# A change to a kernel

A Trainium2 kernel in raw Bass. Each change is traced through the code before it is run; then its result is given, and at the end why.

## The inputs

From the reference program:

~~~python
D_MODEL = 2048
BATCH = 1
SEQ = 256
DEPTH = 1
DEC_BATCH = 8
DEC_SEQ = 16
PAST_LEN = 256
CHUNK = 64
D_POOL = D_MODEL // 4
POOL_WINDOWS = (2, 4, 8, 16)
N_POOL_GROUPS = len(POOL_WINDOWS)
POOL_GROUP = D_POOL // N_POOL_GROUPS
POOL_HIST = max(POOL_WINDOWS) - 1
D_ATTN = D_MODEL - D_POOL
HEAD_DIM = 64
V_DIM = 2 * HEAD_DIM
N_HEADS = D_ATTN // V_DIM
ROT_DIM = HEAD_DIM // 4
ROPE_THETA = 500000.0
Q_BLOCK = 128
D_IN = D_POOL + 3 * D_ATTN
PEER_HEADS = 8
N_KEYS = 128
N_EXPERTS = N_KEYS * N_KEYS
D_KEY = 256
D_HALF = D_KEY // 2
PEER_TOPK = 16
PEER_BLOCK = 128
EPS = 1e-6
kernel_name = "hybrid_pool_diffattn_peer_stream_step"
_drawn_inputs = setup_inputs
def setup_inputs(seed: int = 0) -> dict:
    key = jax.random.key(seed)
    ks = jax.random.split(key, 24)
    f32 = jnp.float32
    nrm = lambda k, shp: jax.random.normal(k, shp, f32)
    return {
        "x_prompt": nrm(ks[0], (BATCH, SEQ, D_MODEL)),
        "x_sample": nrm(ks[1], (DEC_BATCH, DEC_SEQ, D_MODEL)),
        "cache_k": nrm(ks[2], (DEPTH, DEC_BATCH, PAST_LEN, N_HEADS, 2, HEAD_DIM)),
        "cache_v": nrm(ks[3], (DEPTH, DEC_BATCH, PAST_LEN, N_HEADS, V_DIM)),
        "state_pool": nrm(ks[4], (DEPTH, DEC_BATCH, POOL_HIST, D_POOL)),
        "norm1_g": 1.0 + 0.02 * nrm(ks[5], (DEPTH, D_MODEL)),
        "w_in": nrm(ks[6], (DEPTH, D_MODEL, D_IN)) * D_MODEL ** -0.5,
        "w_pool": nrm(ks[7], (DEPTH, N_POOL_GROUPS, POOL_GROUP, POOL_GROUP)) * POOL_GROUP ** -0.5,
        "pool_scale": 1.0 + 0.02 * nrm(ks[8], (DEPTH, D_POOL)),
        "q_norm_g": 1.0 + 0.02 * nrm(ks[9], (DEPTH, HEAD_DIM)),
        "k_norm_g": 1.0 + 0.02 * nrm(ks[10], (DEPTH, HEAD_DIM)),
        "lambda_q1": 0.1 * nrm(ks[11], (DEPTH, HEAD_DIM)),
        "lambda_k1": 0.1 * nrm(ks[12], (DEPTH, HEAD_DIM)),
        "lambda_q2": 0.1 * nrm(ks[13], (DEPTH, HEAD_DIM)),
        "lambda_k2": 0.1 * nrm(ks[14], (DEPTH, HEAD_DIM)),
        "subln_g": 1.0 + 0.02 * nrm(ks[15], (DEPTH, V_DIM)),
        "w_out": nrm(ks[16], (DEPTH, D_MODEL, D_MODEL)) * D_MODEL ** -0.5,
        "norm2_g": 1.0 + 0.02 * nrm(ks[17], (DEPTH, D_MODEL)),
        "w_pq": nrm(ks[18], (DEPTH, D_MODEL, PEER_HEADS * D_KEY)) * D_MODEL ** -0.5,
        "sub_keys": nrm(ks[19], (DEPTH, 2, N_KEYS, D_HALF)) * D_HALF ** -0.5,
        "u_tab": nrm(ks[20], (DEPTH, N_EXPERTS, D_MODEL)) * D_MODEL ** -0.5,
        "v_tab": nrm(ks[21], (DEPTH, N_EXPERTS, D_MODEL)) * PEER_HEADS ** -0.5,
    }
def setup_inputs(seed=0):
    import zlib
    import numpy as np
    out = dict(_drawn_inputs(seed))
    spreads = {}
    factors = {'pool_scale': 50.08, 'q_norm_g': 2.983, 'subln_g': 36.058, 'norm2_g': 19.117}
    for name, (base, spread) in spreads.items():
        noise = np.random.default_rng([zlib.crc32(name.encode()), seed]).standard_normal(out[name].shape)
        drawn = base * np.exp(spread * noise) if base else spread * noise
        out[name] = __import__('jax').numpy.asarray(drawn.astype(out[name].dtype))
    for name, factor in factors.items():
        out[name] = (out[name] * factor).astype(out[name].dtype)
    return out
~~~

## The kernel

This version passes the check below. Parts that the changes do not touch are left out, as marked.

~~~python
import math
from contextlib import ExitStack
import numpy as np
import concourse.bass as bass
from concourse import mybir
P = 128
D = 2048
KC = D // P
SEQ, DEC_B, DEC_S, PAST = 256, 8, 16, 256
NT = (SEQ + DEC_B * DEC_S) // P
T = NT * P
DPOOL, DATT, HEADS, HD, VD = 512, 1536, 12, 64, 128
NG = 3
HG = HEADS // NG
GW = HG * VD
HIST = 15
PH, TOPK, NKEY = 8, 16, 128
EPS = 1e-6
LAM_INIT = 0.8 - 0.6 * math.exp(-0.3)
QS = HD ** -0.5
NEG = -3.0e38
W = 512
KQ = 4
TB = 16
NTB = T // TB
N_WIN, N_WOUT, N_WPQ = 40, 16, 16
BASE_POOL = 36
BASE_WOUT = N_WIN
BASE_WPQ = BASE_WOUT + N_WOUT
BASE_U = BASE_WPQ + N_WPQ
BASE_V = BASE_U + P
N_PARTS = 18
U_ROUTE = NT * N_PARTS
U_DENSE = 4 * (NTB // 2)
U_REST = P - U_ROUTE - U_DENSE
C_ID, C_IOTA, C_ROPE, C_PM, C_SM, C_SEL, C_CV, C_INV = 0, 128, 256, 304, 368, 608, 736, 738
C_END = C_INV + 64 + 6
def constants():
    c = np.zeros((P, C_END), np.float32)
    c[:, C_ID:C_ID + P] = np.eye(P, dtype=np.float32)
    c[:, C_IOTA:C_IOTA + P] = np.arange(P, dtype=np.float32)
    inv = np.float32(500000.0) ** (-np.arange(0, 16, 2, dtype=np.float32) / np.float32(16))
    pos = np.concatenate([np.arange(SEQ), PAST + np.arange(P) % DEC_S]).astype(np.float32)
    ang = (pos[:, None] * inv[None, :].astype(np.float32)).astype(np.float32)
    rope = np.stack([np.cos(ang), np.sin(ang)], 1).astype(np.float32)
    c[:, C_ROPE:C_PM] = rope.reshape(NT, P, 16).transpose(1, 0, 2).reshape(P, 48)
    c[0:64, C_PM:C_SM] = NEG
    c[:, C_SM:C_SEL] = NEG
    c[:, C_SM + 112:C_SM + 128] = 0.0
    for h in range(HG):
        for m in range(2):
            for q in range(DEC_S):
                c[32 * h + 16 * m + q, C_SEL + 32 * h + q] = 1.0
            c[32 * h + 16 * m:32 * h + 16 * m + 16, C_CV + m] = 1.0
    for g in range(4):
        w = 2 ** (g + 1)
        c[:, C_INV + 16 * g:C_INV + 16 * g + 16] = 1.0 / np.minimum(np.arange(16) + 1, w)
    return c
def hybrid_layer(nc, I, O):
    F32, F32R, U32 = mybir.dt.float32, mybir.dt.float32r, mybir.dt.uint32
    ALU, ACT, AX = mybir.AluOpType, mybir.ActivationFunctionType, mybir.AxisListType
    ds = bass.ds
    ctx = ExitStack()
    with ctx:
        ctx.enter_context(nc.allow_non_contiguous_dma(reason="small vectors"))
        KB = 1024
        base = (nc.sbuf_base + 63) // 64 * 64
        arena = ctx.enter_context(nc.sbuf_tensor("arena", [P, 207 * 256], F32, align_bytes=64))
        def at(name, kb, shape, dt=F32):
            return nc.alloc_sbuf_tensor_at(name, shape, dt, offset=base + int(kb * KB))
        xTh = at("xT_hi", 0, [P, KC, T], F32R)
        xTl = at("xT_lo", 24, [P, KC, T], F32R)
        ringH = at("ring_hi", 48, [P, 2, D], F32R)
        ringL = at("ring_lo", 64, [P, 2, D], F32R)
# ... lines 75 to 78 left out
        MX, WK = 101.5, 149.5
# ... lines 80 to 106 left out
        qk = at("qk", WK, [P, 2, NT, GW])
        vs = at("v_new", WK + 12, [P, NT, GW])
        kc = at("k_cache", WK + 18, [P, 2, 2, GW])
        vc = at("v_cache", WK + 26, [P, 2, 2, GW])
# ... lines 111 to 121 left out
        qTs = at("qT_sample", WK + 54, [P, HG, P])
        kTn = at("kT_new", WK + 56, [P, HG, P])
        UP = 528
# ... lines 125 to 158 left out
        psum = ctx.enter_context(nc.psum_tensor("banks", [P, 8, 512], F32))
        bank = [psum[:, i, :] for i in range(8)]
        pS = [psum[:, 1:3, 0:P], psum[:, 1:3, P:3 * P]]
        Gd = nc.dram_tensor("g_dense", (NTB, P, P * TB), F32, kind="Internal").ap()
        Ad = nc.dram_tensor("a_dense", (P, P, T), F32, kind="Internal").ap()
        names = {}
        def sem(n):
            names[n] = ctx.enter_context(nc.semaphore(n))
            return names[n]
# ... lines 168 to 171 left out
        hi_done, lo_done, split_used = sem("hi_done"), sem("lo_done"), sem("split_used")
# ... lines 173 to 175 left out
        proj_ready, proj_free = sem("proj_ready"), sem("proj_free")
        q_sq, q_ss, q_rt, qk_ready = sem("q_sq"), sem("q_ss"), sem("q_rt"), sem("qk_ready")
        kv_stored = sem("kv_stored")
        sT, sTe = sem("s_T"), sem("s_Te")
        p_tr, p_qkT, p_S, p_mx, p_exp, p_W, p_WT, p_WTe, p_o, p_oe = (sem("p_" + x) for x in "tr qkT S mx exp W WT WTe o oe".split())
        cache_in = [sem("cache_in0"), sem("cache_in1")]
        s_q, s_kt, s_kTe, s_S, s_mx, s_exp, s_M, s_w, s_we, s_o, s_oe = (sem("s_" + x) for x in "q kt kTe S mx exp M w we o oe".split())
        o_sq, o_ss, o_rt, o_n, o_t, o_hi, o_lo = (sem("o_" + x) for x in "sq ss rt n t hi lo".split())
        pl_in, pl_zero, pl_tr, pl_up, pl_d, pl_mm, pl_hi, pl_lo = (sem("pl_" + x) for x in "in zero tr up d mm hi lo".split())
# ... lines 185 to 198 left out
        ident = cst[:, C_ID:C_ID + P]
        iota = cst[:, C_IOTA:C_IOTA + P]
        u_v = I["u_tab"][0].rearrange("(r i q) (a d) -> a i q r d", r=4, i=32, q=P, a=4)
        v_v = I["v_tab"][0].rearrange("(p q) d -> p q d", q=P)
        def wait_block(eng, t, blk, n_last):
            if t < NT - 1:
                eng.wait_ge(proj_ready, blk * 2 + (t + 1))
            else:
                eng.wait_ge(split_used, n_last + 3)
        block = ctx.enter_context(nc.Block())
        @block.sync
        def _(sp):
            def load(n, slot, parts, free):
                sp.wait_ge(free[0], free[1])
                for dst, src in parts:
                    sp.dma_start(dst, src).then_inc(raw_ready[slot], 16)
            def weight_step(n, slot, w, kq, cols):
                load(n, slot, [(raw[:, slot, k * W:(k + 1) * W], w[(kq * KQ + k) * P:(kq * KQ + k + 1) * P, cols])
                               for k in range(KQ)], (lo_done, n + 1))
# ... lines 218 to 241 left out
            for dh in range(2):
                with sp.Fori(0, 8) as it:
                    for s in range(8):
# ... lines 245 to 253 left out
                        i2 = it * 16 + 2 * s
                        sp.dma_start(at_[:, slot, :, :], Ad[ds(i2, 2), :, :].rearrange("q p t -> p q t")).then_inc(a_in[slot], 16)
                        load(n, slot, [(raw[32 * a:32 * a + 32, slot, :].rearrange("p (q d) -> p q d", q=2),
                                        v_v[32 * a:32 * a + 32, ds(i2, 2), dh * 1024:(dh + 1) * 1024]) for a in range(4)],
# ... lines 258 to 266 left out
        def _(pool):
            pool.sem_inc(g_free, 2)
            pool.sem_inc(a_free, 2)
            def loop_wait(sem, value, signal=pool_passed):
                pool.wait_ge(sem, value)
                pool.sem_inc(signal, 1)
            pool.wait_ge(tr_free, 12)
            with pool.Fori(0, NG) as g:
                for b in range(DEC_B):
                    j = b % 2
                    loop_wait(s_o, g * 8 + (b + 1))
                    for t, src in ((kc, "cache_k"), (vc, "cache_v")):
                        v = I[src][0, b] .rearrange("(c p) h e -> p c (h e)", p=P) if src == "cache_v" else \
                            I[src][0, b].rearrange("(c p) h m e -> p c (h m e)", p=P)
                        pool.dma_start(t[:, j, :, :], v[:, :, ds(g * GW, GW)]).then_inc(cache_in[j], 16)
                    if b == 1:
                        loop_wait(qk_ready, g * 2 + 2)
                        loop_wait(proj_free, g * 9 + (3 + 9))
                        kp = O["k_prompt"][0, 0].rearrange("s h m e -> s (h m e)")
                        vp = O["v_prompt"][0, 0].rearrange("s h e -> s (h e)")
                        ks = O["k_sample"][0].rearrange("b s h m e -> (b s) (h m e)")
                        vv = O["v_sample"][0].rearrange("b s h e -> (b s) (h e)")
                        for t in range(2):
                            pool.dma_start(kp[t * P:(t + 1) * P, ds(g * GW, GW)], qk[:, 1, t, :]).then_inc(kv_stored, 16)
                            pool.dma_start(vp[t * P:(t + 1) * P, ds(g * GW, GW)], vs[:, t, :]).then_inc(kv_stored, 16)
                        pool.dma_start(ks[:, ds(g * GW, GW)], qk[:, 1, 2, :]).then_inc(kv_stored, 16)
                        pool.dma_start(vv[:, ds(g * GW, GW)], vs[:, 2, :]).then_inc(kv_stored, 16)
            pool.wait_ge(proj_free, 3 + 30)
            pool.dma_start(O["pool_prompt"][0, 0], ptok[P - HIST:P, 1, :]).then_inc(pool_out, 16)
            for b in range(DEC_B):
                pool.dma_start(O["pool_sample"][0, b], ptok[16 * b + 1:16 * b + 16, 2, :]).then_inc(pool_out, 16)
            def store_gelu(m, k):
                loop_wait(gelu_done, m + 3)
                pool.dma_start(Ad[ds(m, 1), :, :].rearrange("o p x -> (o p) x"), aout[:, k, :]).then_inc(a_store[k], 16)
            def stored_gelu(mp):
                for k in range(2):
                    loop_wait(a_store[k], mp * 16 + 16, a_free)
# ... lines 304 to 321 left out
        def _(act):
            A = nc.scalar.activation
# ... lines 324 to 338 left out
            def split_hi(n, slot, src=None):
                if src is None:
                    act.wait_ge(raw_ready[slot], n * 32 + (64 - 32 * (slot % 2)))
                act.wait_ge(split_used, n + 1)
                A(ringH[:, slot, :], raw[:, slot, :], ACT.Copy).then_inc(hi_done, 1)
            def norm_part(p, src, ready):
                for t in range(NT):
                    act.wait_ge(*ready(t))
                    A(junk[:, :], src[:, t, :], ACT.Square, accum_out=ssx[:, t:t + 1]).then_inc(n_sq, 1)
                    act.wait_ge(n_sq, p * 3 + t + 1)
                A(rtx, ssx, ACT.Sqrt, scale=1.0 / D, bias=epsv).then_inc(n_rt, 1)
                for t in range(NT):
                    for q in range(4):
                        n = p * 12 + t * 4 + q
                        act.wait_ge(tr_ready, n + 1)
                        A(xTh[:, 4 * q:4 * q + 4, t * P:(t + 1) * P],
                          bank[3 + q][:, :].rearrange("p (k t) -> p k t", k=4), ACT.Copy).then_inc(tr_hi, 1)
            act.wait_ge(S_const, 16 * 9)
            act.wait_ge(z_done, 1)
            act.wait_ge(lam_a, 1)
            A(lame, lamin[:, 0:2], ACT.Exp).then_inc(lam_b, 1)
            norm_part(0, xin, lambda t: (x_in[t], 16))
            with act.Fori(0, NG) as g:
                def evac_block(blk):
                    dst = qk[:, blk, :, :] if blk < 2 else vs[:, :, :]
                    for t in range(NT):
                        wait_block(act, t, g * 3 + blk, g * 12 + (4 * blk + 3))
                        A(dst[:, t, :], bank[t][:, :], ACT.Copy).then_inc(proj_free, 1)
                for s in range(12):
                    split_hi(g * 12 + s, s % 2)
                    m = s // 4 - 1
                    if s in (4, 8):
                        evac_block(m)
                        act.wait_ge(proj_free, g * 9 + (3 + 3 * m + 3))
                        A(sq[:, m * 3 * GW:(m + 1) * 3 * GW], qk[:, m, :, :].rearrange("p b c -> p (b c)"), ACT.Square).then_inc(q_sq, 1)
                    if s in (5, 9):
                        act.wait_ge(q_ss, g * 2 + (m + 1))
                        A(rt48[:, 24 * m:24 * m + 24], ss48[:, 24 * m:24 * m + 24], ACT.Sqrt, scale=1.0 / HD, bias=epsv).then_inc(q_rt, 1)
                evac_block(2)
                act.wait_ge(sT, g * 2 + 2)
                A(qTs[:, :, :].rearrange("p h t -> p (h t)"), bank[6][:, :], ACT.Copy).then_inc(sTe, 1)
                A(kTn[:, :, :].rearrange("p h t -> p (h t)"), bank[7][:, :], ACT.Copy).then_inc(sTe, 1)
                def p_evac(h):
                    act.wait_ge(p_tr, g * 4 + (h + 1))
                    A(qkT[:, h % 2, :], bank[0][:, :], ACT.Copy).then_inc(p_qkT, 1)
                def p_exps(m):
                    qt = m % 2
                    nk = P * (qt + 1)
                    act.wait_ge(p_mx, g * 8 + (m // 2 * 2 + 2))
                    for c in range(2):
                        last = A(pP[:, qt, c, 0:nk], pS[qt][:, c, :], ACT.Exp,
                                 scale=QS, bias=pst[:, qt, 2 + c:3 + c], accum_out=pst[:, qt, 4 + c:5 + c])
                    last.then_inc(p_exp, 1)
                def p_wev(m):
                    nkt = m % 2 + 1
                    act.wait_ge(p_WT, g * 8 + (m + 2))
                    A(WTp[:, 0:nkt, :].rearrange("p a b -> p (a b)"), bank[3][:, 0:nkt * P], ACT.Copy).then_inc(p_WTe, 1)
                def p_oev(m):
                    act.wait_ge(p_o, g * 8 + (m + 1))
                    A(oall[:, m, :], bank[3][:, 0:P], ACT.Copy).then_inc(p_oe, 1)
                def s_kev(b):
                    act.wait_ge(s_kt, g * 8 + (b + 1))
                    for i in range(2):
                        last = A(kTc[:, b % 2, 2 * i:2 * i + 2, :].rearrange("p h k -> p (h k)"), bank[4 + i][:, :], ACT.Copy)
                    last.then_inc(s_kTe, 1)
                p_evac(0)
                s_kev(0)
                p_exps(0)
                p_exps(1)
                for b in range(DEC_B):
# ... lines 409 to 418 left out
                    act.wait_ge(s_w, g * 8 + (b + 2))
                    A(wTs[:, :, :].rearrange("p a b -> p (a b)"), bank[7][:, 0:384], ACT.Copy).then_inc(s_we, 1)
                    p_oev(b)
                    act.wait_ge(s_o, g * 8 + (b + 3))
                    A(oall[:, 8 + b, :], bank[7][:, 0:P], ACT.Copy).then_inc(s_oe, 1)
                    if next_head:
                        p_exps(b + 1)
                        p_exps(b + 2)
                act.wait_ge(s_oe, g * 8 + 9)
                act.wait_ge(p_oe, g * 8 + 9)
                A(sq[:, 0:D], oall[:, :, :].rearrange("p a b -> p (a b)"), ACT.Square).then_inc(o_sq, 1)
                act.wait_ge(o_ss, g + 1)
                A(ro16, so16, ACT.Sqrt, scale=1.0 / VD, bias=epsv).then_inc(o_rt, 1)
                for i in range(4):
                    act.wait_ge(o_t, g * 4 + (i + 1))
                    if i < 2:
                        A(mixTh[:, ds(g * 4 + (4 + 2 * i), 2), 0:SEQ], bank[3 + i][:, :].rearrange("p (h t) -> p h t", h=2),
                          ACT.Copy, scale=subg).then_inc(o_hi, 1)
                    else:
                        for b in range(4):
# ... lines 439 to 441 left out
                                     ACT.Copy, scale=subg)
                        last.then_inc(o_hi, 1)
                act.wait_ge(kv_stored, g * 96 + 96)
            for kq in range(4):
                split_hi(BASE_POOL + kq, kq % 2)
            act.wait_ge(o_lo, 13)
            act.wait_ge(kv_stored, NG * 96)
            act.dma_start(hist[0:DEC_B * HIST, :], I["state_pool"][0].rearrange("b j c -> (b j) c")).then_inc(pl_in, 16)
            act.dma_start(wpl[:, :, :], I["w_pool"][0].rearrange("g c d -> c g d")).then_inc(pl_in, 16)
            for t in range(NT):
                wait_block(act, t, 9, BASE_POOL + 3)
                A(ptok[:, t, :], bank[t][:, :], ACT.Copy).then_inc(proj_free, 1)
            split_hi(BASE_WOUT, 0)
            split_hi(BASE_WOUT + 1, 1)
            act.wait_ge(pl_zero, 1)
            for gg in range(4):
                act.wait_ge(pl_tr, gg + 1)
                A(ub[:, gg, 16:272], bank[3 + gg][:, 0:256], ACT.Copy)
                A(ub[:, gg, 272:528].rearrange("p (b s) -> p b s", b=8)[:, :, 16:32],
                  bank[3 + gg][:, 256:384].rearrange("p (b s) -> p b s", b=8), ACT.Copy).then_inc(pl_up, 1)
            act.wait_ge(pl_tr, 5)
            for gg in range(4):
# ... lines 464 to 480 left out
            def score_evac(nb):
                for t in range(NT):
                    act.wait_ge(sc_rdy, nb * 3 + t + 1)
                    A(scores[:, t, nb * W:(nb + 1) * W], bank[4 + t][:, :], ACT.Copy).then_inc(sc_ev, 1)
# ... lines 485 to 497 left out
            def u_hi(m, k):
                act.wait_ge(u_turn, m + 3)
                act.wait_ge(split_used, m + (BASE_U + 1))
                A(ringH[:, k, :].rearrange("p (b r i) -> p r b i", b=KC, r=4),
                  uT[:, k, :].rearrange("p (r b i) -> p r b i", r=4, b=KC), ACT.Copy).then_inc(hi_done, 1)
            def gelu(m, k):
                act.wait_ge(split_used, m + (BASE_U + 3))
                act.wait_ge(a_free, m + 1)
                A(aout[:, k, :], bank[k][:, 0:T], ACT.Gelu_apprx_tanh).then_inc(gelu_done, 1)
# ... lines 507 to 550 left out
        def _(dve):
            V = nc.vector
            def drain():
                dve.drain()
            def refined_rsqrt(r, root, total, tmp, n):
                V.reciprocal(r, root)
                V.tensor_scalar(total, total, 1.0 / n, EPS, ALU.mult, ALU.add)
                drain()
                V.tensor_tensor(tmp, r, r, ALU.mult)
                drain()
                V.tensor_tensor(tmp, tmp, total, ALU.mult)
                drain()
                V.tensor_scalar(tmp, tmp, -0.5, 1.5, ALU.mult, ALU.add)
                drain()
                V.tensor_tensor(r, r, tmp, ALU.mult)
                drain()
# ... lines 567 to 584 left out
            def split_lo(n, slot):
                dve.wait_ge(hi_done, n + 1)
                V.tensor_tensor(ringL[:, slot, :], raw[:, slot, :], ringH[:, slot, :].bitcast(F32), ALU.subtract).then_inc(lo_done, 1)
            def norm_part(p, src, gain):
                dve.wait_ge(n_rt, p + 1)
                refined_rsqrt(rrx, rtx, ssx, nwt[:, 0:3], D)
                dve.wait_ge(*gain)
                def scaled(t):
                    if t == 2:
                        dve.wait_ge(tr_ready, p * 12 + 4)
                    if p == 0:
                        V.scalar_tensor_tensor(out=xs[:, t % 2, :], in0=src[:, t, :], scalar=rrx[:, t:t + 1], in1=gbc[:, :],
                                               op0=ALU.mult, op1=ALU.mult).then_inc(xs_ready, 1)
                    else:
                        for a in range(4):
                            last = V.scalar_tensor_tensor(
                                out=xs[:, t % 2, :].rearrange("p (b a j) -> p a b j", b=KC, a=4)[:, a, :, :],
                                in0=src[:, t, a * 512:(a + 1) * 512].rearrange("p (b j) -> p b j", b=KC), scalar=rrx[:, t:t + 1],
                                in1=gbc[:, a * 512:(a + 1) * 512].rearrange("p (b j) -> p b j", b=KC),
                                op0=ALU.mult, op1=ALU.mult)
                        last.then_inc(xs_ready, 1)
                def lo(t):
                    for q in range(4):
                        n = p * 12 + t * 4 + q
                        dve.wait_ge(tr_hi, n + 1)
                        V.tensor_tensor(xTl[:, 4 * q:4 * q + 4, t * P:(t + 1) * P],
                                        bank[3 + q][:, :].rearrange("p (k t) -> p k t", k=4),
                                        xTh[:, 4 * q:4 * q + 4, t * P:(t + 1) * P].bitcast(F32), ALU.subtract).then_inc(tr_free, 1)
                scaled(0)
                scaled(1)
                lo(0)
                scaled(2)
                lo(1)
                lo(2)
            norm_part(0, xin, (g_in1, 16))
            dve.wait_ge(tr_free, 12)
            with dve.Fori(0, NG) as g:
                rope = cst[:, C_ROPE:C_PM].rearrange("p (t c e) -> p t c e", t=NT, c=2)
                tmp = sq[:, 0:4 * 192].rearrange("p (k t h e) -> p k t h e", k=4, t=NT, h=8)
                for s in range(12):
                    split_lo(g * 12 + s, s % 2)
                    m = s // 4 - 1
                    c24 = slice(24 * m, 24 * m + 24)
# ... lines 628 to 650 left out
                def p_max(m):
                    qt = m % 2
                    nk = P * (qt + 1)
                    dve.wait_ge(p_S, g * 4 + (m // 2 + 1))
                    s2 = pS[qt]
                    V.tensor_tensor(s2[:, :, nk - 64:nk], s2[:, :, nk - 64:nk], pm.unsqueeze(1).broadcast_to([P, 2, 64]), ALU.add)
                    drain()
                    V.tensor_reduce(pst[:, qt, 0:2], s2[:, :, 0:nk], AX.X, ALU.max)
                    drain()
                    V.tensor_scalar(pst[:, qt, 2:4], pst[:, qt, 0:2], -QS, None, ALU.mult).then_inc(p_mx, 1)
# ... lines 661 to 673 left out
                def q_diag(b):
                    dve.wait_ge(s_S, g * 8 + (b + 1))
                    V.tensor_copy(qcur[0:64, :, 0:16], qTs[0:64, :, 16 * b:16 * b + 16])
                    V.tensor_copy(qcur[64:128, :, 16:32], qTs[64:128, :, 16 * b:16 * b + 16]).then_inc(s_q, 1)
                def s_max(b):
                    dve.wait_ge(s_S, g * 8 + (b + 2))
                    V.tensor_tensor(bank[6][:, 256:384], bank[6][:, 256:384], cst[:, C_SM + 112 - 16 * b:C_SM + 240 - 16 * b], ALU.add)
                    drain()
                    V.tensor_reduce(sst[:, 0:1], bank[6][:, 0:384], AX.X, ALU.max)
                    drain()
                    V.tensor_scalar(sst[:, 1:2], sst[:, 0:1], -QS, None, ALU.mult).then_inc(s_mx, 1)
                V.memset(qcur[:, :, :], 0.0)
                drain()
                dve.wait_ge(sTe, g * 2 + 2)
                q_diag(0)
                p_max(0)
# ... lines 690 to 699 left out
                    if b % 2 == 1 and b + 1 < DEC_B:
                        p_max(b + 1)
                        p_max(b + 2)
                dve.wait_ge(o_sq, g + 1)
                V.tensor_reduce(so16, sq[:, 0:D].rearrange("p (a e) -> p a e", e=VD), AX.X, ALU.add).then_inc(o_ss, 1)
                dve.wait_ge(o_rt, g + 1)
                refined_rsqrt(rn16, ro16, so16, nwt[:, 0:16], VD)
                V.tensor_scalar(rn16, rn16, 1.0 - LAM_INIT, None, ALU.mult)
                drain()
                V.tensor_tensor(oall[:, :, :], oall[:, :, :], rn16.unsqueeze(2).broadcast_to([P, 16, VD]), ALU.mult).then_inc(o_n, 1)
                for i in range(4):
                    dve.wait_ge(o_hi, g * 4 + (i + 1))
                    if i < 2:
                        mh = mixTh[:, ds(g * 4 + (4 + 2 * i), 2), 0:SEQ]
                        ml = mixTl[:, ds(g * 4 + (4 + 2 * i), 2), 0:SEQ]
                        V.scalar_tensor_tensor(out=ml, in0=bank[3 + i][:, :].rearrange("p (h t) -> p h t", h=2), scalar=subg,
                                               in1=mh.bitcast(F32), op0=ALU.mult, op1=ALU.subtract).then_inc(o_lo, 1)
                    else:
                        for b in range(4):
                            c0 = SEQ + 16 * (4 * (i - 2) + b)
                            last = V.scalar_tensor_tensor(
                                out=mixTl[:, ds(g * 4 + 4, 4), c0:c0 + 16],
                                in0=bank[3 + i][:, b * P:(b + 1) * P].rearrange("p (h t) -> p h t", h=4)[:, :, 0:16], scalar=subg,
                                in1=mixTh[:, ds(g * 4 + 4, 4), c0:c0 + 16].bitcast(F32), op0=ALU.mult, op1=ALU.subtract)
                        last.then_inc(o_lo, 1)
            for kq in range(4):
                split_lo(BASE_POOL + kq, kq % 2)
            dve.wait_ge(kv_stored, NG * 96)
            dve.wait_ge(o_lo, 13)
            V.memset(ub[:, :, :], 0.0).then_inc(pl_zero, 1)
            split_lo(BASE_WOUT, 0)
# ... lines 731 to 755 left out
            def add_residual(nb):
                for t in range(NT):
                    wait_block(dve, t, 10 + nb, BASE_WOUT + 4 * nb + 3)
                    hs = hh[:, t, nb * W:(nb + 1) * W]
                    V.tensor_tensor(hs, bank[t][:, :], hs, ALU.add).then_inc(h_done, 1)
# ... lines 761 to 770 left out
            def turn(m, k):
                dve.wait_ge(raw_ready[k], m * 32 + (64 * (BASE_U // 2 + 1) - 32 * k))
                dve.wait_ge(lo_done, m + (BASE_U + 1))
                V.transpose(uT[:, k, :], raw[:, k, :]).then_inc(u_turn, 1)
            def u_lo(m, k):
                dve.wait_ge(hi_done, m + (BASE_U + 1))
                V.tensor_tensor(ringL[:, k, :].rearrange("p (b r i) -> p r b i", b=KC, r=4),
                                uT[:, k, :].rearrange("p (r b i) -> p r b i", r=4, b=KC),
                                ringH[:, k, :].bitcast(F32).rearrange("p (b r i) -> p r b i", b=KC, r=4), ALU.subtract).then_inc(lo_done, 1)
# ... lines 780 to 782 left out
            def route_index(t, c, part):
                if part == 0:
                    V.tensor_tensor(eqb[:, :, :, :], bhf[:, c].unsqueeze(3).broadcast_to(full),
                                    cst[:, C_IOTA:C_IOTA + 16].unsqueeze(1).unsqueeze(1).broadcast_to(full), ALU.is_equal)
                elif part == 1:
                    V.tensor_tensor(eqb[:, :, :, :], eqb[:, :, :, :], tfh[:, :, c:c + 1, :].broadcast_to(full), ALU.mult)
                else:
                    V.tensor_reduce(route[:, ds(t, 1), 1 + c, :].rearrange("p o (h k) -> p (o h) k", h=PH), eqb[:, :, :, :], AX.X, ALU.add)
# ... lines 791 to 839 left out
            def one_hots(it, qd):
                dve.wait_ge(g_mm, it * 8 + (qd + 1))
                for i in range(4):
                    tk = it * 32 + (qd * 4 + i)
                    V.tensor_scalar(onesA[:, qd % 2, i, :], iota, rT[:, 1, ds(tk, 1)], rT[:, 0, ds(tk, 1)], ALU.is_equal, ALU.mult)
                    last = V.tensor_scalar(onesB[:, qd % 2, i, :], iota, rT[:, 2, ds(tk, 1)], None, ALU.is_equal)
                last.then_inc(ab_ready, 1)
# ... lines 847 to 875 left out
            for dh in range(2):
                with dve.Fori(0, 8) as it:
                    for s in range(8):
# ... lines 879 to 887 left out
                        V.tensor_tensor(xTl[:, 2 * slot:2 * slot + 2, :], wt[:, slot, :, :],
                                        xTh[:, 2 * slot:2 * slot + 2, :].bitcast(F32), ALU.subtract).then_inc(wl_done, 1)
                dve.wait_ge(acc_done, dh + 1)
                for t in range(NT):
# ... lines 892 to 895 left out
        def _(pe):
            MM, TR = nc.tensor.matmul, nc.tensor.transpose
            for one in (p_WT, s_S, s_w):
                pe.sem_inc(one, 1)
            pe.sem_inc(split_used, 2)
            pe.sem_inc(s_o, 2)
            pe.sem_inc(g_mm, 2)
            pe.wait_ge(S_const, 16 * 9)
            def norm_part(p):
                for t in range(NT):
                    pe.wait_ge(xs_ready, p * 3 + t + 1)
                    for q in range(4):
                        n = p * 12 + t * 4 + q
                        if n >= 4:
                            pe.wait_ge(tr_free, n - 3)
                        for i in range(4):
                            k = 4 * q + i
                            last = TR(bank[3 + q][:, i * P:(i + 1) * P], xs[:, t % 2, k * P:(k + 1) * P], ident)
                        last.then_inc(tr_ready, 1)
                pe.wait_ge(tr_free, p * 12 + 12)
            def three(out, h1, l1, h2, l2, first, last):
                MM(out, h1, h2, start=first, stop=False)
                MM(out, h1, l2, start=False, stop=False)
                return MM(out, l1, h2, start=False, stop=last)
            def weight_step(n, slot, kq, xh, xl, free):
                pe.wait_ge(lo_done, n + 3)
                for t in range(NT):
                    if kq == 0:
                        pe.wait_ge(*free(t))
                    for k in range(KQ):
                        c = slice(k * W, (k + 1) * W)
                        ts = slice(t * P, (t + 1) * P)
                        last = three(bank[t][:, :], xh[:, kq * KQ + k, ts], xl[:, kq * KQ + k, ts],
                                     ringH[:, slot, c], ringL[:, slot, c], kq == 0 and k == 0, kq == 3 and k == KQ - 1)
                    if t == NT - 1:
                        last.then_inc(split_used, 1)
                    elif kq == 3:
                        last.then_inc(proj_ready, 1)
            norm_part(0)
            pe.sem_inc(proj_free, 3)
            with pe.Fori(0, NG) as g:
                for s in range(12):
                    weight_step(g * 12 + s, s % 2, s % 4, xTh, xTl, lambda t, s=s: (proj_free, g * 9 + (s // 4 * 3 + t + 1)))
                pe.wait_ge(qk_ready, g * 2 + 2)
                pe.wait_ge(o_lo, g * 4 + 1)
                for m, bk in ((0, 6), (1, 7)):
                    for h in range(HG):
                        last = TR(bank[bk][:, h * P:(h + 1) * P], qk[:, m, 2, h * P:(h + 1) * P], ident)
                    last.then_inc(sT, 1)
                def p_trans(h):
                    for m in range(2):
                        for t in range(2):
                            last = TR(bank[0][:, (2 * m + t) * P:(2 * m + t + 1) * P], qk[:, m, t, h * P:(h + 1) * P], ident)
                    last.then_inc(p_tr, 1)
                def p_scores(h):
                    pe.wait_ge(p_qkT, g * 4 + (h + 1))
                    for qt in range(2):
                        nk = P * (qt + 1)
                        for c in range(2):
                            r = slice(64 * c, 64 * c + 64)
                            last = MM(pS[qt][:, c, :], qkT[r, h % 2, qt * P:(qt + 1) * P],
                                      qkT[r, h % 2, 256:256 + nk], start=True, stop=True)
                    last.then_inc(p_S, 1)
                def p_turn(m):
                    pe.wait_ge(p_W, g * 8 + (m + 1))
                    pe.wait_ge(p_oe, g * 8 + (m + 1))
                    for kt in range(m % 2 + 1):
                        last = TR(bank[3][:, kt * P:(kt + 1) * P], Wp[:, kt * P:(kt + 1) * P], ident)
                    last.then_inc(p_WT, 1)
                def p_values(m):
                    h, qt = divmod(m, 2)
                    pe.wait_ge(p_WTe, g * 8 + (m + 1))
                    for kt in range(qt + 1):
                        last = MM(bank[3][:, 0:P], WTp[:, kt, :], vs[:, kt, h * P:(h + 1) * P], start=kt == 0, stop=kt == qt)
                    last.then_inc(p_o, 1)
                def s_trans(b):
                    pe.wait_ge(cache_in[b % 2], g * 128 + 32 * (b // 2 + 1))
                    pe.wait_ge(s_kTe, g * 8 + (b + 1))
                    for h in range(HG):
                        for c in range(2):
                            last = TR(bank[4 + h // 2][:, (h % 2) * 256 + c * P:(h % 2) * 256 + (c + 1) * P],
                                      kc[:, b % 2, c, h * P:(h + 1) * P], ident)
                    last.then_inc(s_kt, 1)
                def s_scores(b):
                    pe.wait_ge(s_kTe, g * 8 + (b + 2))
                    pe.wait_ge(s_q, g * 8 + (b + 1))
                    pe.wait_ge(s_exp, g * 8 + (b + 1))
                    for h in range(HG):
                        r = slice(32 * h, 32 * h + 32)
                        MM(bank[6][r, 0:256], qcur[:, h, :], kTc[:, b % 2, h, :], start=True, stop=True)
                        last = MM(bank[6][r, 256:384], qcur[:, h, :], kTn[:, h, :], start=True, stop=True)
                    last.then_inc(s_S, 1)
                pe.wait_ge(proj_free, g * 9 + (3 + 9))
                p_trans(0)
                s_trans(0)
                pe.wait_ge(sTe, g * 2 + 2)
                p_scores(0)
                s_scores(0)
                for b in range(DEC_B):
                    next_head = b % 2 == 1 and b + 1 < DEC_B
                    if b + 1 < DEC_B:
                        s_trans(b + 1)
                    p_turn(b)
                    if next_head:
                        p_trans(b // 2 + 1)
                    pe.wait_ge(s_M, g * 8 + (b + 1))
                    pe.wait_ge(s_oe, g * 8 + (b + 1))
# ... lines 1003 to 1007 left out
                        s_scores(b + 1)
                    if next_head:
                        p_scores(b // 2 + 1)
                    pe.wait_ge(s_we, g * 8 + (b + 2))
                    for h in range(HG):
                        for c in range(3):
                            rhs = vc[:, b % 2, c, h * P:(h + 1) * P] if c < 2 else vs[:, 2, h * P:(h + 1) * P]
                            last = MM(bank[7][32 * h:32 * h + 32, 0:P], wTs[:, c, 32 * h:32 * h + 32], rhs, start=c == 0, stop=c == 2)
                    last.then_inc(s_o, 1)
                pe.wait_ge(o_n, g + 1)
                for i in range(4):
                    for j in range(4):
                        last = TR(bank[3 + i][:, j * P:(j + 1) * P], oall[:, 4 * i + j, :], ident)
                    last.then_inc(o_t, 1)
            for kq in range(4):
                weight_step(BASE_POOL + kq, kq % 2, kq, xTh, xTl, lambda t: (proj_free, 27 + t + 1))
            pe.wait_ge(o_lo, 13)
            pe.wait_ge(proj_free, 3 + 30)
            for gg in range(4):
                for t in range(NT):
# ... lines 1028 to 1048 left out
            def key_scores(nb):
                pe.wait_ge(qT_ev, nb * 4 + 4)
                if nb:
                    pe.wait_ge(sc_ev, nb * 3)
                for t in range(NT):
                    for sub in range(4):
                        last = MM(bank[4 + t][:, sub * P:(sub + 1) * P], qTk[:, sub, t * P:(t + 1) * P], keyT[:, sub % 2, :],
                                  start=True, stop=True)
                    last.then_inc(sc_rdy, 1)
# ... lines 1058 to 1076 left out
            def u_step(m, k):
                pe.wait_ge(lo_done, m + (BASE_U + 3))
                pe.wait_ge(gelu_done, m + 1)
                for b in range(KC):
                    c = slice(b * P, (b + 1) * P)
                    last = three(bank[k][:, 0:T], ringH[:, k, c], ringL[:, k, c], xTh[:, b, :], xTl[:, b, :], b == 0, b == KC - 1)
                last.then_inc(split_used, 1)
            def dense_weights(it, qd):
                pe.wait_ge(ab_ready, it * 8 + (qd + 1))
                pe.wait_ge(g_ev, it * 8 + (qd + 1))
                for i in range(4):
                    last = MM(bank[6 + qd % 2][:, i * P:(i + 1) * P], onesA[:, qd % 2, i, :], onesB[:, qd % 2, i, :],
                              start=True, stop=True)
                last.then_inc(g_mm, 1)
# ... lines 1091 to 1131 left out
INS = ["x_prompt", "x_sample", "cache_k", "cache_v", "state_pool", "norm1_g", "w_in", "w_pool", "pool_scale", "q_norm_g",
       "k_norm_g", "lambda_q1", "lambda_k1", "lambda_q2", "lambda_k2", "subln_g", "w_out", "norm2_g", "w_pq", "sub_keys",
       "u_tab", "v_tab"]
OUTS = [("y_prompt", (1, SEQ, D)), ("y_sample", (DEC_B, DEC_S, D)), ("k_prompt", (1, 1, SEQ, HEADS, 2, HD)),
# ... lines 1136 to 1138 left out
def kernel(**inputs):
# ... lines 1140 to 1147 left out
    for name, a in arrays.items():
        ins[name[3:]] = nc.dram_tensor(name, a.shape, _mybir.dt.from_np(a.dtype), kind="ExternalInput").ap()
    for name, shape in OUTS:
        outs[name] = nc.dram_tensor("out_" + name, shape, _mybir.dt.float32, kind="ExternalOutput").ap()
# ... lines 1152 to 1155 left out
~~~

## The check

Each version is built for the chip and then run in the instruction-level simulator with its race detector on. The run must end, and the outputs must be finite and agree with the reference within bounds. A version can fail by a data race, a semaphore race, a deadlock, NaN or inf, wrong values, a read of memory that it has not written, or a refusal by the build. The simulator fills memory that was never written with NaN and refuses most reads of bytes that still belong to an earlier tile.

## Change 1, to the kernel above

~~~diff
--- before.py
+++ after.py
@@ -33,6 +33,7 @@
 U_ROUTE = NT * N_PARTS
 U_DENSE = 4 * (NTB // 2)
 U_REST = P - U_ROUTE - U_DENSE
+AHEAD = 3
 C_ID, C_IOTA, C_ROPE, C_PM, C_SM, C_SEL, C_CV, C_INV = 0, 128, 256, 304, 368, 608, 736, 738
 C_END = C_INV + 64 + 6
 def constants():
@@ -178,7 +179,8 @@
         kv_stored = sem("kv_stored")
         sT, sTe = sem("s_T"), sem("s_Te")
         p_tr, p_qkT, p_S, p_mx, p_exp, p_W, p_WT, p_WTe, p_o, p_oe = (sem("p_" + x) for x in "tr qkT S mx exp W WT WTe o oe".split())
-        cache_in = [sem("cache_in0"), sem("cache_in1")]
+        kc_in = [sem("k_cache_in0"), sem("k_cache_in1")]
+        vc_in = [sem("v_cache_in0"), sem("v_cache_in1")]
         s_q, s_kt, s_kTe, s_S, s_mx, s_exp, s_M, s_w, s_we, s_o, s_oe = (sem("s_" + x) for x in "q kt kTe S mx exp M w we o oe".split())
         o_sq, o_ss, o_rt, o_n, o_t, o_hi, o_lo = (sem("o_" + x) for x in "sq ss rt n t hi lo".split())
         pl_in, pl_zero, pl_tr, pl_up, pl_d, pl_mm, pl_hi, pl_lo = (sem("pl_" + x) for x in "in zero tr up d mm hi lo".split())
@@ -274,11 +276,12 @@
             with pool.Fori(0, NG) as g:
                 for b in range(DEC_B):
                     j = b % 2
+                    loop_wait(s_kt, g * 8 + (b + 1))
+                    kv = I["cache_k"][0, b].rearrange("(c p) h m e -> p c (h m e)", p=P)
+                    pool.dma_start(kc[:, j, :, :], kv[:, :, ds(g * GW, GW)]).then_inc(kc_in[j], 16)
                     loop_wait(s_o, g * 8 + (b + 1))
-                    for t, src in ((kc, "cache_k"), (vc, "cache_v")):
-                        v = I[src][0, b] .rearrange("(c p) h e -> p c (h e)", p=P) if src == "cache_v" else \
-                            I[src][0, b].rearrange("(c p) h m e -> p c (h m e)", p=P)
-                        pool.dma_start(t[:, j, :, :], v[:, :, ds(g * GW, GW)]).then_inc(cache_in[j], 16)
+                    vv = I["cache_v"][0, b].rearrange("(c p) h e -> p c (h e)", p=P)
+                    pool.dma_start(vc[:, j, :, :], vv[:, :, ds(g * GW, GW)]).then_inc(vc_in[j], 16)
                     if b == 1:
                         loop_wait(qk_ready, g * 2 + 2)
                         loop_wait(proj_free, g * 9 + (3 + 9))
@@ -358,13 +361,15 @@
             act.wait_ge(lam_a, 1)
             A(lame, lamin[:, 0:2], ACT.Exp).then_inc(lam_b, 1)
             norm_part(0, xin, lambda t: (x_in[t], 16))
+            for s in range(AHEAD):
+                split_hi(s, s % 2)
             with act.Fori(0, NG) as g:
-                def evac_block(blk):
+                def evac_block(blk, tiles=range(NT)):
                     dst = qk[:, blk, :, :] if blk < 2 else vs[:, :, :]
-                    for t in range(NT):
+                    for t in tiles:
                         wait_block(act, t, g * 3 + blk, g * 12 + (4 * blk + 3))
                         A(dst[:, t, :], bank[t][:, :], ACT.Copy).then_inc(proj_free, 1)
-                for s in range(12):
+                for s in range(AHEAD, 12):
                     split_hi(g * 12 + s, s % 2)
                     m = s // 4 - 1
                     if s in (4, 8):
@@ -374,10 +379,6 @@
                     if s in (5, 9):
                         act.wait_ge(q_ss, g * 2 + (m + 1))
                         A(rt48[:, 24 * m:24 * m + 24], ss48[:, 24 * m:24 * m + 24], ACT.Sqrt, scale=1.0 / HD, bias=epsv).then_inc(q_rt, 1)
-                evac_block(2)
-                act.wait_ge(sT, g * 2 + 2)
-                A(qTs[:, :, :].rearrange("p h t -> p (h t)"), bank[6][:, :], ACT.Copy).then_inc(sTe, 1)
-                A(kTn[:, :, :].rearrange("p h t -> p (h t)"), bank[7][:, :], ACT.Copy).then_inc(sTe, 1)
                 def p_evac(h):
                     act.wait_ge(p_tr, g * 4 + (h + 1))
                     A(qkT[:, h % 2, :], bank[0][:, :], ACT.Copy).then_inc(p_qkT, 1)
@@ -397,12 +398,18 @@
                     act.wait_ge(p_o, g * 8 + (m + 1))
                     A(oall[:, m, :], bank[3][:, 0:P], ACT.Copy).then_inc(p_oe, 1)
                 def s_kev(b):
-                    act.wait_ge(s_kt, g * 8 + (b + 1))
+                    act.wait_ge(s_kt, g * 8 + (b + 3))
                     for i in range(2):
                         last = A(kTc[:, b % 2, 2 * i:2 * i + 2, :].rearrange("p h k -> p (h k)"), bank[4 + i][:, :], ACT.Copy)
                     last.then_inc(s_kTe, 1)
+                evac_block(2, (0, 1))
+                act.wait_ge(qk_ready, g * 2 + 2)
+                s_kev(0)
+                act.wait_ge(sT, g * 2 + 2)
+                A(qTs[:, :, :].rearrange("p h t -> p (h t)"), bank[6][:, :], ACT.Copy).then_inc(sTe, 1)
+                A(kTn[:, :, :].rearrange("p h t -> p (h t)"), bank[7][:, :], ACT.Copy).then_inc(sTe, 1)
+                evac_block(2, (2,))
                 p_evac(0)
-                s_kev(0)
                 p_exps(0)
                 p_exps(1)
                 for b in range(DEC_B):
@@ -424,9 +431,12 @@
                     if next_head:
                         p_exps(b + 1)
                         p_exps(b + 2)
+                    if b in (2, 4):
+                        split_hi(g * 12 + (12 + b // 2 - 1), b // 2 - 1)
                 act.wait_ge(s_oe, g * 8 + 9)
                 act.wait_ge(p_oe, g * 8 + 9)
                 A(sq[:, 0:D], oall[:, :, :].rearrange("p a b -> p (a b)"), ACT.Square).then_inc(o_sq, 1)
+                split_hi(g * 12 + 14, 0)
                 act.wait_ge(o_ss, g + 1)
                 A(ro16, so16, ACT.Sqrt, scale=1.0 / VD, bias=epsv).then_inc(o_rt, 1)
                 for i in range(4):
@@ -442,7 +452,7 @@
                                      ACT.Copy, scale=subg)
                         last.then_inc(o_hi, 1)
                 act.wait_ge(kv_stored, g * 96 + 96)
-            for kq in range(4):
+            for kq in range(AHEAD, 4):
                 split_hi(BASE_POOL + kq, kq % 2)
             act.wait_ge(o_lo, 13)
             act.wait_ge(kv_stored, NG * 96)
@@ -618,10 +628,12 @@
                 lo(2)
             norm_part(0, xin, (g_in1, 16))
             dve.wait_ge(tr_free, 12)
+            for s in range(AHEAD):
+                split_lo(s, s % 2)
             with dve.Fori(0, NG) as g:
                 rope = cst[:, C_ROPE:C_PM].rearrange("p (t c e) -> p t c e", t=NT, c=2)
                 tmp = sq[:, 0:4 * 192].rearrange("p (k t h e) -> p k t h e", k=4, t=NT, h=8)
-                for s in range(12):
+                for s in range(AHEAD, 12):
                     split_lo(g * 12 + s, s % 2)
                     m = s // 4 - 1
                     c24 = slice(24 * m, 24 * m + 24)
@@ -700,8 +712,11 @@
                     if b % 2 == 1 and b + 1 < DEC_B:
                         p_max(b + 1)
                         p_max(b + 2)
+                    if b in (2, 4):
+                        split_lo(g * 12 + (12 + b // 2 - 1), b // 2 - 1)
                 dve.wait_ge(o_sq, g + 1)
                 V.tensor_reduce(so16, sq[:, 0:D].rearrange("p (a e) -> p a e", e=VD), AX.X, ALU.add).then_inc(o_ss, 1)
+                split_lo(g * 12 + 14, 0)
                 dve.wait_ge(o_rt, g + 1)
                 refined_rsqrt(rn16, ro16, so16, nwt[:, 0:16], VD)
                 V.tensor_scalar(rn16, rn16, 1.0 - LAM_INIT, None, ALU.mult)
@@ -722,7 +737,7 @@
                                 in0=bank[3 + i][:, b * P:(b + 1) * P].rearrange("p (h t) -> p h t", h=4)[:, :, 0:16], scalar=subg,
                                 in1=mixTh[:, ds(g * 4 + 4, 4), c0:c0 + 16].bitcast(F32), op0=ALU.mult, op1=ALU.subtract)
                         last.then_inc(o_lo, 1)
-            for kq in range(4):
+            for kq in range(AHEAD, 4):
                 split_lo(BASE_POOL + kq, kq % 2)
             dve.wait_ge(kv_stored, NG * 96)
             dve.wait_ge(o_lo, 13)
@@ -899,6 +914,7 @@
                 pe.sem_inc(one, 1)
             pe.sem_inc(split_used, 2)
             pe.sem_inc(s_o, 2)
+            pe.sem_inc(s_kt, 2)
             pe.sem_inc(g_mm, 2)
             pe.wait_ge(S_const, 16 * 9)
             def norm_part(p):
@@ -917,31 +933,33 @@
                 MM(out, h1, h2, start=first, stop=False)
                 MM(out, h1, l2, start=False, stop=False)
                 return MM(out, l1, h2, start=False, stop=last)
+            def weight_tile(n, slot, kq, t, xh, xl, free):
+                if t == 0:
+                    pe.wait_ge(lo_done, n + 3)
+                if kq == 0:
+                    pe.wait_ge(*free(t))
+                for k in range(KQ):
+                    c = slice(k * W, (k + 1) * W)
+                    ts = slice(t * P, (t + 1) * P)
+                    last = three(bank[t][:, :], xh[:, kq * KQ + k, ts], xl[:, kq * KQ + k, ts],
+                                 ringH[:, slot, c], ringL[:, slot, c], kq == 0 and k == 0, kq == 3 and k == KQ - 1)
+                if t == NT - 1:
+                    last.then_inc(split_used, 1)
+                elif kq == 3:
+                    last.then_inc(proj_ready, 1)
             def weight_step(n, slot, kq, xh, xl, free):
-                pe.wait_ge(lo_done, n + 3)
                 for t in range(NT):
-                    if kq == 0:
-                        pe.wait_ge(*free(t))
-                    for k in range(KQ):
-                        c = slice(k * W, (k + 1) * W)
-                        ts = slice(t * P, (t + 1) * P)
-                        last = three(bank[t][:, :], xh[:, kq * KQ + k, ts], xl[:, kq * KQ + k, ts],
-                                     ringH[:, slot, c], ringL[:, slot, c], kq == 0 and k == 0, kq == 3 and k == KQ - 1)
-                    if t == NT - 1:
-                        last.then_inc(split_used, 1)
-                    elif kq == 3:
-                        last.then_inc(proj_ready, 1)
+                    weight_tile(n, slot, kq, t, xh, xl, free)
             norm_part(0)
             pe.sem_inc(proj_free, 3)
+            for s in range(AHEAD):
+                weight_step(s, s % 2, s, xTh, xTl, lambda t: (proj_free, t + 1))
             with pe.Fori(0, NG) as g:
-                for s in range(12):
-                    weight_step(g * 12 + s, s % 2, s % 4, xTh, xTl, lambda t, s=s: (proj_free, g * 9 + (s // 4 * 3 + t + 1)))
-                pe.wait_ge(qk_ready, g * 2 + 2)
-                pe.wait_ge(o_lo, g * 4 + 1)
-                for m, bk in ((0, 6), (1, 7)):
-                    for h in range(HG):
-                        last = TR(bank[bk][:, h * P:(h + 1) * P], qk[:, m, 2, h * P:(h + 1) * P], ident)
-                    last.then_inc(sT, 1)
+                def w_in_tile(s, t):
+                    weight_tile(g * 12 + s, s % 2, s % 4, t, xTh, xTl, lambda t: (proj_free, g * 9 + (s // 4 * 3 + t + 1)))
+                for s in range(AHEAD, 12):
+                    for t in range(NT - 1 if s == 11 else NT):
+                        w_in_tile(s, t)
                 def p_trans(h):
                     for m in range(2):
                         for t in range(2):
@@ -969,7 +987,7 @@
                         last = MM(bank[3][:, 0:P], WTp[:, kt, :], vs[:, kt, h * P:(h + 1) * P], start=kt == 0, stop=kt == qt)
                     last.then_inc(p_o, 1)
                 def s_trans(b):
-                    pe.wait_ge(cache_in[b % 2], g * 128 + 32 * (b // 2 + 1))
+                    pe.wait_ge(kc_in[b % 2], g * 64 + 16 * (b // 2 + 1))
                     pe.wait_ge(s_kTe, g * 8 + (b + 1))
                     for h in range(HG):
                         for c in range(2):
@@ -985,17 +1003,29 @@
                         MM(bank[6][r, 0:256], qcur[:, h, :], kTc[:, b % 2, h, :], start=True, stop=True)
                         last = MM(bank[6][r, 256:384], qcur[:, h, :], kTn[:, h, :], start=True, stop=True)
                     last.then_inc(s_S, 1)
+                pe.wait_ge(o_lo, g * 4 + 1)
+                s_trans(0)
+                pe.wait_ge(qk_ready, g * 2 + 2)
+                for m, bk in ((0, 6), (1, 7)):
+                    for h in range(HG):
+                        last = TR(bank[bk][:, h * P:(h + 1) * P], qk[:, m, 2, h * P:(h + 1) * P], ident)
+                    last.then_inc(sT, 1)
+                w_in_tile(11, 2)
+                pe.wait_ge(proj_free, g * 9 + (3 + 7))
+                p_trans(0)
+                pe.wait_ge(sTe, g * 2 + 2)
+                s_scores(0)
                 pe.wait_ge(proj_free, g * 9 + (3 + 9))
-                p_trans(0)
-                s_trans(0)
-                pe.wait_ge(sTe, g * 2 + 2)
                 p_scores(0)
-                s_scores(0)
                 for b in range(DEC_B):
                     next_head = b % 2 == 1 and b + 1 < DEC_B
                     if b + 1 < DEC_B:
                         s_trans(b + 1)
                     p_turn(b)
+                    if b == 6:
+                        w_in_tile(12, 0)
+                    if b == 7:
+                        w_in_tile(12, 2)
                     if next_head:
                         p_trans(b // 2 + 1)
                     pe.wait_ge(s_M, g * 8 + (b + 1))
@@ -1008,18 +1038,28 @@
                         s_scores(b + 1)
                     if next_head:
                         p_scores(b // 2 + 1)
+                    if b == 6:
+                        pe.wait_ge(p_exp, g * 8 + 8)
+                        w_in_tile(12, 1)
+                    if b == 7:
+                        w_in_tile(13, 0)
                     pe.wait_ge(s_we, g * 8 + (b + 2))
+                    pe.wait_ge(vc_in[b % 2], g * 64 + 16 * (b // 2 + 1))
                     for h in range(HG):
                         for c in range(3):
                             rhs = vc[:, b % 2, c, h * P:(h + 1) * P] if c < 2 else vs[:, 2, h * P:(h + 1) * P]
                             last = MM(bank[7][32 * h:32 * h + 32, 0:P], wTs[:, c, 32 * h:32 * h + 32], rhs, start=c == 0, stop=c == 2)
                     last.then_inc(s_o, 1)
+                w_in_tile(13, 1)
+                w_in_tile(13, 2)
+                for t in range(NT):
+                    w_in_tile(14, t)
                 pe.wait_ge(o_n, g + 1)
                 for i in range(4):
                     for j in range(4):
                         last = TR(bank[3 + i][:, j * P:(j + 1) * P], oall[:, 4 * i + j, :], ident)
                     last.then_inc(o_t, 1)
-            for kq in range(4):
+            for kq in range(AHEAD, 4):
                 weight_step(BASE_POOL + kq, kq % 2, kq, xTh, xTl, lambda t: (proj_free, 27 + t + 1))
             pe.wait_ge(o_lo, 13)
             pe.wait_ge(proj_free, 3 + 30)
~~~

### Trace

1. Hunks in order.
- `AHEAD = 3`: weight steps pulled forward.
- `cache_in` becomes `kc_in`, `vc_in`, two semaphores each.
- Pool: the `kc` load waits on `s_kt`, the `vc` load on `s_o`.
- ACT: `split_hi` 0..2 before the loop; the loop is 3..11; `evac_block` takes `tiles`; `s_kev` waits for b+3 and `s_kev(0)` moves ahead of the bank 6/7 copies; `split_hi` 12 and 13 at b = 2, 4, and 14 after the Square; pool stage from 3.
- DVE: the same for `split_lo`.
- PE: `s_kt` seeded with 2; `weight_tile`; group start reordered; tiles of steps 12, 13, 14 (banks 0 to 2) placed in b = 6, 7 and after; new waits on `vc_in` and `p_exp`.

2. Does any `kc` load overwrite a slot still being read? `loop_wait(s_kt, g * 8 + (b + 1))` with seed 2: g=0, b=0,1 want 1 and 2 and pass. b=2 wants 3, met by `s_trans(0)`, the last reader of slot 0. b=7 wants 8, `s_trans(5)`. g=1, b=0 wants 9, `s_trans(6)`, slot 0 again. `s_kt` rises with the final transpose, and the Trainium skill (TensorE page) says matmuls complete in program order. Closed.

3. Counts of `kc_in`: four DMAs of 16 per slot and group, 64. `s_trans(7)` at g=1 waits 64+16·4=128, exact. The next load of the slot is issued only after that read, so two loads never share a semaphore in flight. `vc_in` has the same arithmetic; its next load follows `s_o`, whose matmuls follow `pe.wait_ge(vc_in[b % 2], ...)`. `vc` is read only there. The local name `vv` is rebound at b=1 to the output before its store. Closed.

4. Does Pool block PE? At b=1 Pool waits `proj_free` g*9+12, but both `kc` loads (b=0, b=1) and both `vc` loads are already issued. `s_trans(0)` needs only `kc_in[0]`. At g=1, b=0 needs `s_o` 9, from b=6 of group 0. No cycle. `pool_passed` gets more increments; its waiters, if any, are not printed.

5. Initial steps. ACT `split_hi(0)`, `(1)` need `split_used` 1 and 2: seed 2. `split_hi(2)` needs 3, given by PE step 0, which is before PE's loop. PE step 0 needs `lo_done` 3, i.e. one split above a seed of 2 implied by `n + 3` (the seeding line is not printed). DVE emits `split_lo(0..2)` before its loop. `free` is `proj_free` t+1 with 3 seeded. `tr_free` 12 precedes the reads of xT. Step 3 then runs inside the loop, slot 1, kq 3. The left-out DVE lines of that loop are not seen for s below 3; printed ACT actions are at 4, 5, 8, 9 only.

6. Group start, banks 4 and 5. `pe.wait_ge(o_lo, g * 4 + 1)` now precedes `s_trans(0)`. `o_lo` starts at 1 in effect (`o_lo, 13` after 12), so at g=1 the value 5 means every read of banks 3..6 by DVE is done, and each follows its `o_hi`. `s_trans(0)` also waits `s_kTe` g*8+1. Closed.

7. `s_kev(0)` writes `kTc` earlier; could it land on rope scratch, the layout being left out? `act.wait_ge(qk_ready, g * 2 + 2)` is put before it, the same event that formerly stood behind `sT`. Its wait g*8+3 is seed 2 plus `s_trans(0)`. Closed by that line.

8. Order of the two queues. PE: 11 tiles 0,1; `s_trans(0)`; `qk_ready`; transposes into 6,7; tile (11,2); wait g*9+10; `p_trans(0)`. ACT: evac tiles 0,1 (`proj_ready`, PE has incremented both), `qk_ready`, `s_kev(0)`, `sT`, copies, then tile 2 on `split_used` g*12+14, which tile (11,2) meets. DVE reaches `qk_ready` from blocks 0 and 1 and ACT's s=9 square root, all earlier. No cycle.

9. Banks there. `p_trans(0)` writes bank 0 after `proj_free` 3+9g+7, tile 0's evacuation. `s_scores(0)` writes bank 6 after `sTe` g*2+2, and `q_diag(0)` waits only `sTe` and `s_S`. `p_scores(0)` writes banks 1, 2 after g*9+12. The sample read of `vs[:, 2]` comes after that same wait. Closed.

10. Tile (12,0) in bank 0 at b=6. The last other user is `p_trans(3)`, issued at b=5; `p_scores(3)` waited `p_qkT` g*4+4, after ACT's copy. The free wait is g*9+10, already true. `g` = 2 gives 28 = 27+0+1, and n = 36 = `BASE_POOL`, kq 0. Closed.

11. Tile (12,1) in bank 1 at b=6. `p_max(7)` and `p_exps(7)` still use banks 1 and 2 from b=5. `p_turn(6)` does not cover `p_exps(7)`. The added `pe.wait_ge(p_exp, g * 8 + 8)` covers eight `p_exps` per group, if `p_exp` has no seed; it is not among PE's seeds, and ACT's opening lines and DVE's waits on it are left out. p_exps follow `p_max` through `p_mx`, so DVE is covered too. ACT reaches `p_exps(7)` at the end of b=5 without needing PE's b=6 work. Tile (12,2) at b=7 inherits the wait.

12. Does a partial sum in banks 0..2 survive? `start` clears bits of a bank per the Trainium skill's PSUM page. From step 12 to the next group's step 3, other matmuls write banks 3 to 7 only. Kept. Tile order within each step is 0,1,2, so `split_used` rises only at the end of that step.

13. Ring slots. `split_hi(12)` at b=2 waits `split_used` g*12+13, steps 0..10 done, slot 0. `split_hi(13)` waits 14, step 11 done. `split_hi(14)` waits 15, step 12, which ends at PE b=7 before the last `s_o` that the Square awaits. `raw_ready[0]` for n=12 is 12·32+64=448, seven loads of 64, right. PE (14,·) waits `lo_done` g*12+17, from `split_lo(14)` after `so16`. Then next group's split 3 waits steps 0..13. Closed.

14. Could DVE stall at `split_lo(12)` at the end of b=2? It awaits ACT's end of b=2, hence `s_o` of b=2, hence `s_scores(3)` and `s_q` for 3. `q_diag(0)` stands outside the loop, so `q_diag(b+1)` fits inside trip b, ahead of the new line; the calls are left out. If so, no cycle. Likewise b=4. PE does not need step 12 until b=6.

15. Do the weights arrive? `load` waits `lo_done` n+1, so n=36 needs split 34. The sync lines between are left out; the printed part shows no further wait. At group 2, PE steps 36..38 use kq 0..2, and step 39 remains in `range(AHEAD, 4)` on all three engines.

16. Forecast: every printed count closes. The riskiest access is tile (12,1) into bank 1 beside the softmax reads, closed by the `p_exp` wait; next is DVE's split at b=2. What remains uncertain lies in left-out lines. A pass is expected.

Verdict before the run: it passes the check (chance of passing: 88 in 100).

### Result

The version passed the check.

## Why change 1 passed

A near version failed with a data race:

~~~text
RaceCondition: Single-core race (core 0)
WRITE(kT_cache_68) without proper synchronization with prior op READ(qk_squares_67) which is DVE instruction #69, but this WRITE is only synchronized with DVE instructions through #64.
Prior Instruction I-3117 : DVE TensorTensor out=[dt.float32@qk_62_set+1536:[[3072, 128], [64, 24], [1, 8]]] in=[dt.float32@qk_squares_67_set:[[3072, 128], [1, 192]], dt.float32@qk_squares_67_set+192:[[3072, 128], [1, 192]]] op=AluOpType.subtract 
[cut]
~~~

From that version to this one:

~~~diff
--- before.py
+++ after.py
@@ -404,4 +404,5 @@
                     last.then_inc(s_kTe, 1)
                 evac_block(2, (0, 1))
+                act.wait_ge(qk_ready, g * 2 + 2)
                 s_kev(0)
                 act.wait_ge(sT, g * 2 + 2)
~~~

The easiest place to break is ACT's early `s_kev(0)`, which writes `kTc`. The message shows that `kT_cache` overlaps `qk_squares`, evidently `sq`; both allocations are left out. DVE uses that scratch in `tmp = sq[:, 0:4 * 192]...`.

In the old kernel `s_kev(0)` came after `act.wait_ge(sT, g * 2 + 2)`, and PE raised `sT` only after `pe.wait_ge(qk_ready, g * 2 + 2)`. ACT therefore learned through PE that DVE had finished. Change 1 puts `s_trans(0)` before PE's wait on `qk_ready`, so `s_kt` no longer carries that order. ACT's own `act.wait_ge(qk_ready, g * 2 + 2)` restores it.

The near version lacks only that line. Its message names the write of `kT_cache` against DVE #69, a subtract that reads 192-element runs of `qk_squares`. DVE was known complete only through #64. The output offset 1536 is 3 × 512, the start of block 1 of `qk`: the rotary work on the keys.

The deciding rule is in the overview page of the Trainium skill: engines run in parallel and order each other only through semaphores. The message shows the missing order. The `qk_ready` increment is in left-out lines; the pass indicates that it covers these reads.

On a chip. No chip run of this version is shown, and a pass in the simulator leaves that open.

The trace in hindsight. Step 7 decided it: it asked whether the earlier `kTc` write could land on rope scratch and closed that with ACT's `qk_ready` wait, the exact line the near version lacks. The overlap itself rested on left-out allocations; the message settles it. Step 16 ranked bank 1 as riskiest; no run shows that version without the `p_exp` wait (not run).

Steps 5, 11, 14 and 15 leaned on left-out lines: the `lo_done` seed, an unseeded `p_exp`, the place of `q_diag(b+1)`, and the weight loads. The pass shows no deadlock or race from these in the simulator.

To carry over. When a change moves a write to overlaid memory ahead of a wait, check which other engine's reads that wait had ordered indirectly, and that a wait, direct or through another engine, still orders their completion before the write.
